# A change to a kernel

A Trainium2 kernel in raw Bass. Each change is traced through the code before it is run; then its result is given, and at the end why.

## The inputs

From the reference program:

~~~python
D_MODEL = 1024
BATCH = 1
SEQ = 256
DEPTH = 1
CHUNK = 64
Q_BLOCK = 128
MIX_WIDTH = D_MODEL
POOL_WIDTH = MIX_WIDTH // 2
POOL_WINDOWS = (2, 4, 8, 16)
POOL_GROUPS = len(POOL_WINDOWS)
POOL_GROUP_DIM = POOL_WIDTH // POOL_GROUPS
ATTN_WIDTH = MIX_WIDTH - POOL_WIDTH
DIFF_HEAD_DIM = 64
V_HEAD_DIM = 2 * DIFF_HEAD_DIM
N_DIFF_HEADS = ATTN_WIDTH // V_HEAD_DIM
IN_WIDTH = POOL_WIDTH + 3 * ATTN_WIDTH
D_FF = 2816
CONV_WIDTH = 3
ROPE_THETA = 10000.0
EPS = 1e-6
D_MIX = 2 * D_MODEL
SSD_WIDTH = D_MIX // 2
SSD_HEAD_DIM = 64
SSD_HEADS = SSD_WIDTH // SSD_HEAD_DIM
SSD_GROUPS = 2
SSD_STATE = 128
SSD_CONV = 4
SSD_XBC = SSD_WIDTH + 2 * SSD_GROUPS * SSD_STATE
ML_WIDTH = D_MIX - SSD_WIDTH
ML_HEADS = 8
ML_HEAD_DIM = ML_WIDTH // ML_HEADS
ML_CONV = 4
IN_COLS = (SSD_WIDTH + SSD_XBC + SSD_HEADS) + (4 * ML_WIDTH + 2 * ML_HEADS)
MOE_GROUPS = 4
EXPERTS_PER_GROUP = 8
N_EXPERTS = MOE_GROUPS * EXPERTS_PER_GROUP
TOP_K = 2
D_EXPERT = D_MODEL // 2
STAB_INIT = -1e30
def setup_inputs(seed=0):
    out = dict(first_inputs(seed))
    for name, value in second_inputs(seed + 1).items():
        if name != "x":
            out[name + "_2"] = value
    return out
def setup_inputs(seed=0):
    import zlib
    import numpy as np
    out = dict(_drawn_inputs(seed))
    spreads = {}
    factors = {'lambda_k2': 4.926,
     'conv_b': 2.695,
     'ml_conv_b_2': 3.43,
     'ml_i_bias_2': 64.0,
     'ml_norm_w_2': 12.517,
     'router_e_b_2': 24.151,
     'norm_f_w_2': 8.023,
     'lambda_q1': 3.803,
     'ssd_conv_b_2': 4.544,
     'ssd_norm_w_2': 4.34,
     'norm2_w_2': 3.085,
     'router_g_b_2': 5.183}
    for name, (base, spread) in spreads.items():
        noise = np.random.default_rng([zlib.crc32(name.encode()), seed]).standard_normal(out[name].shape)
        drawn = base * np.exp(spread * noise) if base else spread * noise
        out[name] = __import__('jax').numpy.asarray(drawn.astype(out[name].dtype))
    for name, factor in factors.items():
        out[name] = (out[name] * factor).astype(out[name].dtype)
    return out
~~~

## The kernel

This version passes the check below. Parts that the changes do not touch are left out, as marked.

~~~python
from contextlib import ExitStack
import numpy as np
import concourse.bass as bass
from concourse import mybir
P = 128
T = 2
S = 256
D = 1024
ALU = mybir.AluOpType
ACT = mybir.ActivationFunctionType
F32 = mybir.dt.float32
F32R = mybir.dt.float32r
I32 = mybir.dt.int32
AX = mybir.AxisListType.X
EPS = 1e-6
# ... lines 16 to 53 left out
def constants():
# ... lines 55 to 82 left out
    return c, pool.reshape(P, 1536)
KS = 0.25 * 128 ** -0.5
NSC = 64 ** -0.5
NG = FF // 2
LEAST = 4
# ... lines 88 to 97 stand in the diff
V_ROUTE = numbered(["h2l", "ge2", "mm", "units", "dm", "gates"])
A_ROUTE = numbered(["h2h", "ge2", "dm"])
# ... lines 100 to 109 stand in the diff
FT0 = numbered([("up", g) for g in range(NG)] + [("xbc", c) for c in range(6)]
               + [(n, c) for c in range(4) for n in ("mq", "mk")])
CVT = numbered([("xbc", c, f) for c in range(6) for f in range(2)]
# ... lines 113 to 162 left out
        self.sem, self.n = sem, 0
    def up(self):
        self.n += 1
        return self.sem
def bc(ap, *shape):
    return ap.broadcast_to(list(shape))
def build(nc, a, out):
    ctx = ExitStack()
    with ctx:
        def sb(name, *shape, dt=F32):
            return ctx.enter_context(nc.sbuf_tensor(name, [P, *shape], dt))
        def sem(name):
            return ctx.enter_context(nc.semaphore("s_" + name))
# ... lines 176 to 178 left out
        HTH, HTL = sb("HTH", 8, S, dt=F32R), sb("HTL", 8, S, dt=F32R)
        MXH, MXL = sb("MXH", 8, S, dt=F32R), sb("MXL", 8, S, dt=F32R)
        wsh, wsl = sb("wsh", 288, dt=F32R), sb("wsl", 288, dt=F32R)
        cn = sb("cn", NCN)
        pt = sb("pt", NPT)
        br = sb("br", NBR)
        X = sb("X", T, D)
        H = sb("H", T, D)
        TMP = sb("TMP", 2, 512)
# ... lines 188 to 190 left out
        bank = [ctx.enter_context(nc.psum_tensor(f"bank{i}", [P, 512], F32)) for i in range(8)]
# ... lines 192 to 200 left out
        ident, slt, ux = const("ident", 128), const("slt", 128), const("ux", 384)
        def ptcol(name, i=0, n=1):
            return pt[:, PT[name] + i:PT[name] + i + n]
# ... lines 204 to 214 left out
        mx, nm, sums, rr = small(4), small(4), small(4), small(4)
        os_, orr = small(8), small(8)
# ... lines 217 to 226 left out
        ZZ, XBCT, XS, VV = big(0, T, D), big(2048, 12, S), big(5120, T, D), big(7168, T, D)
        pool_a = BIG[:, 9216:10752]
        pool_w = BIG[:, 10752:11264].rearrange("p (g c) -> p g c", g=4)
        ang, kk, kc = (XBCT[:, 0, 64 * i:64 * i + 64].rearrange("p (t f) -> p t f", t=T) for i in range(3))
# ... lines 231 to 243 left out
        OG = XBCT[:, 0:8, :].rearrange("p (t a) b -> p t (a b)", t=T)
# ... lines 245 to 249 left out
        YM = XS
# ... lines 251 to 280 left out
        XCH, XCL = ([v[:, 4 * i:4 * i + 4, :].rearrange("p a (b c) -> p (a b) c", c=128) for i in range(2)]
                    for v in (MXH, MXL))
        HIH, HIL = ([HTH[:, o + i:o + i + 1, :].rearrange("p a (b c) -> p (a b) c", c=128)
                     for i in range(2)] for o in (0, 2))
        SG = [cvf[:, i * 512:(i + 1) * 512] for i in range(2)]
# ... lines 286 to 299 stand in the diff
            return (0 if kind == "mq" else 8) + 2 * c + f, QKT[:, 4 * (c % 2) + (2 if kind == "mk" else 0) + f, :]
        d_x = [sem(f"d_x{t}") for t in range(T)]
        d_cn, d_cn2, d_pt, d_pos, d_br, d_pa, d_pw, d_gb, d_wsm, d_iota, d_wrt, d_gbf, d_out = (
# ... lines 303 to 305 left out
        p_used, p_cols, p_tok0, p_rt, p_score, p_pmean, p_pmix, p_prob, p_av, p_ft0, p_sp, p_spT, p_cb, p_xsT = (
# ... lines 307 to 310 left out
        a_wh, a_sq, a_h1, a_colh, a_rot, a_vcp, a_pcp, a_rtc, a_lam, a_ex, a_atc, a_pmc, a_pmh, a_osq, a_upi, a_sil, \
            a_uph = (sem("a_" + n) for n in ("wh", "sq", "h1", "colh", "rot", "vcp", "pcp", "rtc", "lam", "ex", "atc",
                                             "pmc", "pmh", "osq", "upi", "sil", "uph"))
        a_cvi, a_cvs, a_cth, a_whs, a_sptv, a_ln, a_aexp, a_zs, a_xsc, a_sege, a_vv, a_og, a_gsq, a_emx, a_stc, a_ogt, \
            a_nexp, a_csq = (sem("a_" + n) for n in ("cvi", "cvs", "cth", "whs", "sptv", "ln", "aexp", "zs", "xsc",
# ... lines 316 to 324 stand in the diff
                                                  "gz", "gn", "dd", "nmx", "sv", "ymd", "cen", "gh", "xa"))
        v_route, v_sel, v_xst, v_gm, v_xc, v_gs, v_hid, v_hil, v_yg, v_yl, v_fo = (
            sem("v_" + n) for n in ("route", "sel", "xst", "gm", "xc", "gs", "hid", "hil", "yg", "yl", "fo"))
# ... lines 328 to 330 left out
        def sync(e):
            def load_piece(i, src):
                if i >= RAW:
                    if is_whole(i - RAW):
                        e.wait_ge(p_used, i - RAW + 1)
                    else:
                        e.wait_ge(v_wl, splits_before(i - RAW) + 1)
                dst = raw[i % RAW][:, :].rearrange("p (k n) -> p k n", k=src.shape[1])
                e.dma_start(dst, src).then_inc(d_raw[i % RAW], 16)
# ... lines 340 to 392 left out
            for t in range(T):
                e.wait_ge(v_fo, t + 1)
                e.dma_start(out[t * P:(t + 1) * P, :], X[:, t, :]).then_inc(d_out, 16)
            e.wait_ge(d_out, 16 * T)
        def scalar(e):
            own = Count(own_a)
            def split(i):
# ... lines 400 to 402 left out
                e.activation(WH[i % HL][:, :], raw[i % RAW][:, :], ACT.Copy).then_inc(a_wh, 1)
# ... lines 404 to 408 left out
                    e.activation(cvf, X[:, t, :], ACT.Square, accum_out=ss[:, t:t + 1]).then_inc(a_sq, 1)
# ... lines 410 to 423 stand in the diff
                else:
                    e.wait_ge(p_used, piece + 1)
            e.dma_start(br[:, :], a["br"].partition_broadcast(P)).then_inc(d_br, 16)
            e.dma_start(pool_a, a["pool_a"]).then_inc(d_pa, 16)
# ... lines 428 to 434 stand in the diff
                e.wait_ge(v_ang, i + 1)
# ... lines 436 to 438 left out
            for t in range(T):
                evac("v", t, PI["v", 1])
                e.activation(VV[:, t, 0:512], bank[4 + t][:, :], ACT.Copy).then_inc(a_vcp, 1)
            for t in range(T):
                for c in range(2):
                    e.wait_ge(p_rt, 2 * t + c + 1)
                    e.activation(RT8[:, 4 * c:4 * c + 4, t * 128:(t + 1) * 128],
                                 bank[6 + c][:, :].rearrange("p (k s) -> p k s", k=4), ACT.Copy).then_inc(a_rtc, 1)
            e.wait_ge(v_lam, 1)
            e.activation(lm[:, 2:4], lm[:, 0:2], ACT.Exp).then_inc(a_lam, 1)
            def soft(h):
                for n in range(2):
# ... lines 451 to 454 left out
                    for i, (c0, c1) in enumerate(HALF_C):
                        e.activation(sx[:, c0:c1], sx[:, c0:c1], ACT.Exp, bias=nm[:, 2 * n + i:2 * n + i + 1],
                                     scale=NSC, accum_out=sums[:, 2 * n + i:2 * n + i + 1]).then_inc(a_ex, 1)
# ... lines 458 to 476 left out
            for g in range(4):
                e.wait_ge(p_pmean, g + 1)
                e.activation(dT[:, g, :], bank[2 + g % 2][:, 0:256], ACT.Copy).then_inc(a_pmc, 1)
# ... lines 480 to 489 left out
            for t in range(T):
# ... lines 491 to 502 stand in the diff
                    split(PI["gate", g] + 2)
                    split(PI["val", g] + 2)
                    for f in range(2):
# ... lines 506 to 512 left out
                        for half in range(2):
                            c = 22 * half + j
                            e.activation(ub[:, half, :], bank[w][:, half * 256:half * 256 + 256], ACT.Identity,
                                         bias=ptcol("conv_b", c), scale=ptcol("conv_w", 88 + c)).then_inc(a_upi, 1)
# ... lines 517 to 521 left out
                        e.activation(MXH[:, 2 * (g % 2) + f, :], ub[:, 1, :], ACT.Copy).then_inc(a_uph, 1)
                if 0 < g < NG:
                    split(PI["down", g - 1] + 2)
# ... lines 525 to 531 stand in the diff
                             else ("ml_conv_w_2", "ml_conv_b_2", 16))
                for f in range(2):
# ... lines 534 to 546 left out
                    e.activation(u, bank[banks[f]][:, 0:256], ACT.Identity, bias=ptcol(cb, j),
                                 scale=ptcol(cw, 3 * n + j)).then_inc(a_cvi, 1)
# ... lines 549 to 588 left out
            for h in range(17):
                if h < 16:
# ... lines 591 to 593 left out
                    e.activation(EE[h % 3], bank[4 + h % 2][:, 0:384], ACT.Exp).then_inc(a_sege, 1)
                if h % 2 == 0 and h < 16:
                    n, kh = fill[h // 2]
                    split(PI[n, kh] + 2)
                    if kh:
                        c = int(n[1])
                        for t in range(T):
                            evac(n, t, PI[n, 1])
                            if n[0] == "v":
                                e.activation(VV[:, t, c * 512:(c + 1) * 512], bank[6 + t][:, :],
                                             ACT.Copy).then_inc(a_vv, 1)
                            else:
                                e.activation(OG[:, t, c * 512:(c + 1) * 512], bank[6 + t][:, :],
                                             ACT.Copy).then_inc(a_og, 1)
# ... lines 608 to 615 stand in the diff
                for t, (c0, c1) in enumerate(HALF_C):
                    e.activation(DD[h % 2][:, c0:c1], DD[h % 2][:, c0:c1], ACT.Exp,
                                 bias=nmx[:, t, h:h + 1]).then_inc(a_emx, 1)
            def ml_turned(h):
# ... lines 620 to 622 left out
                e.activation(ST[h % 2], bank[MLY[h]][:, 0:384], ACT.Copy).then_inc(a_stc, 1)
            def centre_squares(g):
                for t in range(T):
                    e.wait_ge(v_cen, 2 * g + t + 1)
                    e.activation(TMP[:, t, :].rearrange("p (h c) -> p h c", h=4), heads4(YM, t, g),
                                 ACT.Square).then_inc(a_csq, 1)
# ... lines 629 to 636 stand in the diff
                if h < 6:
# ... lines 638 to 651 left out
                if h == 3:
                    e.wait_ge(a_og, 4)
                    e.activation(OG, OG, ACT.Tanh, scale=0.5).then_inc(a_ogt, 1)
                elif h == 4:
                    e.activation(nmx[:, :, 0:4], nmx[:, :, 0:4], ACT.Exp).then_inc(a_nexp, 1)
# ... lines 657 to 671 stand in the diff
            e.wait_ge(a_h1, HROW["n2"])
            e.activation(H2H, H[:, :, :], ACT.Copy).then_inc(a_route, 1)
            e.wait_ge(p_sp, 2)
            e.activation(TMP[0:36, 1, 0:256], bank[4][0:36, 0:256], ACT.Copy).then_inc(a_sptv, 1)
# ... lines 676 to 687 left out
            for k in range(8):
                w = GATB[2 * k]
                e.wait_ge(p_gat, 2 * k + 1)
                e.activation(XST[k // 4][:, k % 4, 0:NS // 2], bank[w][:, 0:NS // 2], ACT.Copy,
                             scale=ptcol("norm2_w_2", k)).then_inc(a_xst, 1)
# ... lines 693 to 753 left out
            for j in range(NT):
                for hf in range(2):
                    i = 2 * j + hf
                    e.activation(WH[i // 4][:, (i % 4) * 512:(i % 4 + 1) * 512], YACC[hf][:, j, :],
                                 ACT.Copy).then_inc(a_yh, 1)
            squares("out", (v_xadd, v_xadd), (10, 12))
        def vector(e):
            own = Count(own_v)
            def split(i):
                e.wait_ge(a_wh, splits_before(i) + 1)
                r, h, l = raw[i % RAW][:, :], WH[i % HL], WL[i % HL]
                e.tensor_tensor(l[:, :], r, h[:, :].bitcast(F32), ALU.subtract).then_inc(v_wl, 1)
            def mean_eps(dst, src, n):
                return e.tensor_scalar(dst, src, 1.0 / n, EPS, ALU.mult, ALU.add)
            def row0(name):
                for t in range(T):
                    e.wait_ge(a_sq, SQ[name, t])
# ... lines 771 to 801 stand in the diff
                else:
                    e.wait_ge(p_used, piece + 1)
            def add_to_x(banks):
                for i, b in enumerate(banks):
# ... lines 806 to 813 stand in the diff
            e.tensor_copy(posf, sm[:, 0:2].bitcast(I32)).then_inc(own.up(), 1)
            e.wait_ge(d_cn, 16)
            e.wait_ge(own.sem, own.n)
            for t in range(T):
                e.tensor_scalar(ang[:, t, :], const("invf", 32), posf[:, t:t + 1], None,
# ... lines 819 to 822 left out
            for dst, kb, off_ in ((sin, kk, 0.0), (cos, kc, 0.25)):
                if not off_:
                    e.wait_ge(own.sem, own.n)
                e.tensor_scalar(kb, ang, 1.0 / 6.283185307179586, off_, ALU.mult, ALU.add).then_inc(own.up(), 1)
                e.wait_ge(own.sem, own.n)
                e.tensor_scalar(kb, kb, MAGIC, None, ALU.add).then_inc(own.up(), 1)
# ... lines 829 to 841 left out
            def rope(c, t):
                src = bank[4 + 2 * c + t][:, :].rearrange("p (g f) -> p g f", f=32)
# ... lines 844 to 849 left out
                else:
                    e.wait_ge(v_rope, k)
                e.tensor_tensor(A, src, cb, ALU.mult).then_inc(own.up(), 1)
                e.tensor_tensor(B, src, sbb, ALU.mult).then_inc(v_ropm, 1)
# ... lines 854 to 856 left out
                e.wait_ge(v_ropm, k + 1)
                e.tensor_tensor(o[:, :, 0, :], Av[:, :, 0, :], Bv[:, :, 1, :], ALU.subtract)
                e.tensor_tensor(o[:, :, 1, :], Bv[:, :, 0, :], Av[:, :, 1, :], ALU.add).then_inc(v_rope, 1)
            for c in range(2):
                split(2 * c + 2)
                split(2 * c + 3)
                for t in range(T):
                    rope(c, t)
            split(6)
# ... lines 866 to 872 stand in the diff
                e.tensor_tensor(lt, br[:, 128 * i:128 * i + 64], br[:, 128 * i + 64:128 * i + 128],
# ... lines 874 to 877 left out
                else:
                    e.reduce_sum(lm[:, 1:2], lt, AX).then_inc(v_lam, 1)
            e.wait_ge(a_lam, 1)
            e.tensor_tensor(lm[:, 4:5], lm[:, 3:4], lm[:, 2:3], ALU.subtract).then_inc(own.up(), 1)
            e.wait_ge(own.sem, own.n)
            e.tensor_scalar(lm[:, 5:6], lm[:, 4:5], -0.2, None, ALU.add).then_inc(own.up(), 1)
# ... lines 884 to 914 left out
            def pool_mix(g):
# ... lines 916 to 919 left out
                e.tensor_scalar(tv, bank[2 + g % 2][:, 0:256], ptcol("pool_scale", g), None,
                                ALU.mult).then_inc(v_pmv, 1)
                e.wait_ge(a_pmh, g + 1)
                e.tensor_tensor(MXL[:, g, :], tv, MXH[:, g, :].bitcast(F32), ALU.subtract).then_inc(v_pml, 1)
# ... lines 924 to 933 left out
            for t in range(T):
                o = bank[t][:, :].rearrange("p (h c) -> p h c", h=4)
                ov = orr[:, 4 * t:4 * t + 4]
# ... lines 937 to 959 stand in the diff
                    split(PI["gate", g] + 2)
                    split(PI["val", g] + 2)
                    for f in range(2):
# ... lines 963 to 979 left out
                        e.tensor_tensor(MXL[:, 2 * (g % 2) + f, :], ub[:, 1, :],
                                        MXH[:, 2 * (g % 2) + f, :].bitcast(F32), ALU.subtract).then_inc(v_mxl, 1)
# ... lines 982 to 985 left out
            for t in range(T):
                e.wait_ge(a_sq, SQ["fin", t])
                mean_eps(rs[:, t:t + 1], ss[:, t:t + 1], D).then_inc(v_ms, 1)
            e.wait_ge(d_gb, 16)
            for t in range(T):
                e.wait_ge(g_rstd, RSTD["fin", t])
# ... lines 992 to 998 stand in the diff
                for f in range(2):
# ... lines 1000 to 1002 left out
                    b = bank[banks[f]]
# ... lines 1004 to 1064 left out
            def group_norm(g):
                e.wait_ge(a_gsq, 2 * g + 2)
                mean_eps(grs[:, 2 * g:2 * g + 2], gss[:, 2 * g:2 * g + 2], 512).then_inc(v_ms, 1)
                e.wait_ge(g_rstd, RSTD[f"ssd{g}"])
                for t in range(T):
                    yv = XS[:, t, g * 512:(g + 1) * 512]
                    e.tensor_scalar(yv, yv, grs[:, 2 * g + t:2 * g + t + 1], None, ALU.mult).then_inc(v_gn, 1)
            fill = [(n, kh) for n in ("v0", "v1", "o0", "o1") for kh in range(2)]
            e.wait_ge(v_cbv, 2)
            for h in range(17):
                if h < 16:
                    e.wait_ge(a_sege, h + 1)
                    e.tensor_tensor(EE[h % 3], EE[h % 3], CB[:, h // 8, :], ALU.mult).then_inc(v_ww, 1)
                if h % 2 == 0 and h < 16:
                    split(PI[fill[h // 2]] + 2)
                if h == 9:
                    gated(0)
# ... lines 1082 to 1094 stand in the diff
                DDi = DD[h % 2]
                e.wait_ge(p_mld, h + 1)
                if h > 1:
                    e.wait_ge(p_mlT, h - 1)
                e.tensor_tensor(DDi, bank[4 + h % 2][:, 0:384], const("neg", 384), ALU.add).then_inc(v_dd, 1)
                e.wait_ge(v_dd, h + 1)
# ... lines 1101 to 1139 left out
            def centre(g, after):
# ... lines 1141 to 1146 left out
                for t in range(T):
# ... lines 1148 to 1152 left out
                    mean_eps(va[:, b, :], va[:, b, :], 128).then_inc(v_ms, 1)
            def gate_heads(g):
                for t in range(T):
                    yv, ov = heads4(YM, t, g), heads4(OG, t, g)
                    e.wait_ge(g_rstd, RSTD[f"ml{g}", t])
                    e.tensor_tensor(yv, yv, ov, ALU.mult).then_inc(own.up(), 1)
                for t in range(T):
                    yv = heads4(YM, t, g)
                    e.wait_ge(own.sem, own.n - 1 + t)
                    e.scalar_tensor_tensor(out=yv, in0=yv, scalar=0.5,
                                           in1=bc(va[:, 2 * t + g, :].unsqueeze(2), P, 4, 128), op0=ALU.mult,
                                           op1=ALU.mult).then_inc(v_gh, 1)
# ... lines 1165 to 1172 stand in the diff
                ml_sums(h)
# ... lines 1174 to 1189 left out
                if h == 3:
                    e.wait_ge(a_ogt, 1)
                    e.tensor_scalar(OG, OG, 1.0, None, ALU.add).then_inc(own.up(), 1)
                elif h == 4:
                    divide(0)
                    mu_done = own.n
                elif h == 5:
# ... lines 1197 to 1211 stand in the diff
            e.tensor_tensor(H2L, H[:, :, :], H2H.bitcast(F32), ALU.subtract).then_inc(v_route, 1)
            e.wait_ge(p_spT, 2)
            e.wait_ge(v_route, V_ROUTE["h2l"])
            for t in range(T):
                e.tensor_tensor(L[:, t, :], bank[5][:, t * 64:t * 64 + 36], brow("router_g_b_2", 36),
                                ALU.add).then_inc(own.up(), 1)
# ... lines 1218 to 1382 left out
            def unit(u):
# ... lines 1384 to 1387 left out
                for k in range(2):
                    xs4 = XST[k].rearrange("p k (t c) -> p k t c", t=NT)
                    dh, dl = XCH[u % 2][:, 4 * k:4 * k + 4, :], XCL[u % 2][:, 4 * k:4 * k + 4, :]
# ... lines 1391 to 1516 left out
        def tensor(e):
# ... lines 1518 to 1521 left out
            def warm(n, w):
                for _ in range(n):
                    e.matmul(bank[w][:, 0:128], ident, ident, start=True, stop=True)
            def piece(i, k):
                e.wait_ge(v_wl, splits_before(i) + 1)
                return [v[i % HL][:, :].rearrange("p (k n) -> p k n", k=k) for v in (WH, WL)]
            def transpose4(w, src):
# ... lines 1529 to 1543 stand in the diff
                    if free:
                        e.wait_ge(free[t][0], free[t][1])
                    for k in range(4):
                        ts = slice(t * 128, (t + 1) * 128)
                        p = three(bank[banks[t]][:, :], lh[:, 4 * kh + k, ts], ll[:, 4 * kh + k, ts], wh[:, k, :],
# ... lines 1549 to 1553 left out
            def feature_tiles(i, banks, c, free, half, between=None):
                wh, wl = piece(i, 8)
                for f in range(2):
                    if free:
                        e.wait_ge(free[f][0], free[f][1])
                    for k in range(8):
                        fs = slice(f * 128, (f + 1) * 128)
                        p = three(bank[banks[f]][:, c:c + 256], wh[:, k, fs], wl[:, k, fs], HTH[:, k, :],
                                  HTL[:, k, :], k == 0, k == 7)
                    if f:
                        p.then_inc(p_used, 1)
                    elif half:
                        p.then_inc(p_ft0, 1)
# ... lines 1567 to 1575 stand in the diff
            tok_half(HTH, HTL, PI["v", 0], 0, (4, 5), ((v_ropm, 1), (v_ropm, 2)))
            tok_half(HTH, HTL, PI["v", 1], 1, (4, 5), tok0=True)
            for t in range(T):
                for c in range(2):
                    e.wait_ge(v_rope, 2 * c + t + 1)
                    if t:
                        e.wait_ge(a_rtc, c + 1)
                    else:
                        e.wait_ge(v_ropm, 3 + c)
# ... lines 1585 to 1645 left out
            av(3)
# ... lines 1647 to 1662 stand in the diff
                    feature_tiles(PI["gate", g], ws, 0,
                                  ((v_upt, 2 * g - 3), (v_upt, 2 * g - 2)) if g > 1 else (), False)
                    feature_tiles(PI["val", g], ws, 256, (), True)
                if g:
                    wh, wl = piece(PI["down", g - 1], 2)
                    for f in range(2):
                        j, s = 2 * (g - 1) + f, 2 * ((g - 1) % 2) + f
                        e.wait_ge(v_mxl, j + 1)
                        for t in range(T):
                            for hf in range(2):
                                ts, hs = slice(t * 128, (t + 1) * 128), slice(hf * 512, (hf + 1) * 512)
                                p = three(bank[2 * t + hf][:, :], MXH[:, s, ts], MXL[:, s, ts], wh[:, f, hs],
# ... lines 1675 to 1683 stand in the diff
                              ((v_cvt, k - 4), (v_cvt, k - 3)) if c > 1 else (), True)
# ... lines 1685 to 1709 left out
            for t in range(T):
                for b in range(2):
# ... lines 1712 to 1715 left out
                    for k in range(4):
                        m = e.transpose(bank[4 + b][:, k * 128:(k + 1) * 128],
                                        XBCT[:, 4 * b + k, t * 128:(t + 1) * 128], ident)
                    m.then_inc(p_xsT, 1)
            tok_half(HTH, HTL, PI["z1", 0], 0, (6, 7), ((a_zs, 1), (a_zs, 2)))
            tok_half(HTH, HTL, PI["z1", 1], 1, (6, 7), tok0=True)
            def ssd_seg(h):
# ... lines 1723 to 1732 stand in the diff
                e.matmul(b[:, 0:256], la[:, 0:128], ux[:, 0:256], start=True, stop=False)
                e.matmul(b[:, 128:256], la[:, 256:384], ux[:, 0:128], start=False, stop=True)
                e.matmul(b[:, 256:384], la[:, 128:256], ux[:, 0:128], start=True, stop=True).then_inc(p_seg, 1)
            def ssd_y(h):
                hb, hc, ee = h // 8, (h % 8) * 64, EE[h % 3]
                xd0, xd1 = XDT[:, 0, h * 64:(h + 1) * 64], XDT[:, 1, h * 64:(h + 1) * 64]
                e.wait_ge(v_ww, h + 1)
# ... lines 1740 to 1745 left out
            for h in range(17):
                if h < 16:
                    ssd_seg(h)
                if h % 2 == 0 and h < 16:
                    n, kh = fill[h // 2]
                    tok_half(HTH, HTL, PI[n, kh], kh, (6, 7), () if kh else fill_free[n], tok0=kh)
# ... lines 1752 to 1767 stand in the diff
                e.matmul(b[:, 0:128], ux[:, 0:128], R[:, 0:128], start=True, stop=True)
# ... lines 1769 to 1771 left out
            def ml_s(h):
# ... lines 1773 to 1779 stand in the diff
                    e.wait_ge(a_stc, h)
# ... lines 1781 to 1783 left out
            def ml_y(h):
                if h < 7:
                    e.wait_ge(v_dd, h + 2)
# ... lines 1787 to 1800 left out
            def conv(kind, c, free, between=None):
                feature_tiles(PI[kind, c], (6, 7), 0, free, True, between)
            def cvt_free(kind, c):
                k = CVT[kind, c, 0]
                return (v_cvt, k - 2), (v_cvt, k - 1)
# ... lines 1806 to 1818 stand in the diff
                ml_s(h)
                if h < 6:
                    kind, c = "mk" if h % 2 else "mq", h // 2 + 1
                    free = ((v_xa, 1), (v_xa, 2)) if h == 5 else cvt_free(kind, c)
                    conv(kind, c, free, lambda h=h: ml_y(h))
                    ml_v(h)
                if h == 4:
                    e.wait_ge(v_coll, COL["ssd1", 1])
# ... lines 1827 to 1829 left out
                if h == 6:
                    k = CVT["mk", 3, 0]
                    tok_half(MXH, MXL, PI["wm1", 0], 0, (6, 7), ((v_cvt, k), (v_cvt, k + 1)))
                if h == 7:
                    tok_half(MXH, MXL, PI["wm1", 1], 1, (6, 7), tok0=True)
                if h > 5:
# ... lines 1836 to 1856 stand in the diff
            bw = bank[6]
# ... lines 1858 to 1902 left out
            def down(u, i):
                wh, wl = piece(i, 2)
# ... lines 1905 to 1921 left out
            def unit(u):
# ... lines 1923 to 1926 left out
                for b in range(2):
# ... lines 1928 to 1931 left out
                    for kh in range(2):
                        wh, wl = piece(i, 4)
# ... lines 1934 to 1969 left out
        block = ctx.enter_context(nc.Block())
# ... lines 1971 to 2004 left out
~~~

## The check

Each version is built for the chip and then run in the instruction-level simulator with its race detector on. The run must end, and the outputs must be finite and agree with the reference within bounds. A version can fail by a data race, a semaphore race, a deadlock, NaN or inf, wrong values, a read of memory that it has not written, or a refusal by the build. The simulator fills memory that was never written with NaN and refuses most reads of bytes that still belong to an earlier tile. The race detector takes semaphore waits and drains, with what follows from them, as order. Queue order serves between TensorE's matmuls and transposes, except in the row-tile case below; on another engine it does not order a compute instruction's write after an earlier compute instruction's read, whatever the distance. It also counts as data races, when nothing orders them, two engines on one PSUM bank and 32-partition quadrant, reads included; two matmuls from different row tiles of one tiling mode into one bank and quadrant; and two Pool instructions in which different Q7 cores both read or both write the same 16 partitions, the cores being counted from each operand's start partition. A wait on an engine's compute instruction covers its earlier compute instructions. Most reads of SBUF or PSUM bytes last written under another tensor's name are refused, padding included.

## Change 1, to the kernel above

~~~diff
--- before.py
+++ after.py
@@ -88,10 +88,8 @@
 HALF_C = ((0, 128), (128, 384))
 def numbered(names):
     return {n: i + 1 for i, n in enumerate(names)}
-COL = numbered([(s, t, b) for s in ("mix",) for t in range(T) for b in range(2)] + [("attn", t) for t in range(T)]
-               + [(s, t, b) for s in ("ffn", "n1") for t in range(T) for b in range(2)]
-               + [(s, t) for s in ("ssd0", "ssd1", "ml0", "ml1") for t in range(T)]
-               + [("n2", t, b) for t in range(T) for b in range(2)])
+COL = numbered([(s, j) for s in ("mix", "attn", "ffn", "n1", "ssd0", "ssd1", "ml0", "ml1", "n2")
+                for j in range(4 if s in ("mix", "ffn", "n1", "n2") else 2)])
 RSTD = numbered([(s, t) for s in ("mix", "attn", "ffn", "fin", "n1") for t in range(T)] + ["ssd0", "ssd1"]
                 + [(s, t) for s in ("ml0", "ml1", "n2", "out") for t in range(T)])
 SQ = numbered([(s, t) for s in ("mix", "ffn", "fin", "n1", "n2", "out") for t in range(T)])
@@ -100,10 +98,6 @@
 P_ROUTE = numbered(["counts", "gates"])
 HROW = numbered(["mix", "ffn", "n1", "n2"])
 TOK0 = numbered(["q", "k", "v", "p", "z0", "z1", "v0", "v1", "o0", "o1", "wm0", "wm1", "we0", "we1"])
-COLJ = {n: (n[2] if len(n) == 3 else n[1]) for n in COL}
-COLJ.update({("ssd0", 0): 0, ("ssd0", 1): 0})
-COLJ.update({(s, t): 1 - t for s in ("ssd1", "ml0", "ml1") for t in range(T)})
-COLJ.update({("n2", t, b): 1 - b for t in range(T) for b in range(2)})
 MLS = [4, 5, 4, 5, 4, 5, 4, 4]
 MLY = [5, 4, 5, 4, 5, 4, 5, 5]
 GATB = [7, 0, 1, 2, 3, 4, 5, 6] * 2
@@ -286,14 +280,10 @@
         GU = [(0, 1), (2, 3)]
         TBK, YB = 4, (6, 7)
         tri, ones = ux[:, 0:128], ux[:, 128:256]
-        def cols4(v):
-            return v.rearrange("p (k c) -> p k c", k=4)
         def heads4(v, t, g):
             return v[:, t, g * 512:(g + 1) * 512].rearrange("p (h c) -> p h c", h=4)
         def sx_of(h, n):
             return Sx[:, ((h % 2) * 2 + n) * 384:((h % 2) * 2 + n + 1) * 384]
-        def col_dst(name, dh, dl, t, b):
-            return [d[:, 4 * b:4 * b + 4, t * 128:(t + 1) * 128] for d in (dh, dl)]
         def conv_tile(kind, c, f):
             if kind == "xbc":
                 return 2 * c + f, XBCT[:, 2 * c + f, :]
@@ -316,9 +306,9 @@
                                                      "sege", "vv", "og", "gsq", "emx", "stc", "ogt", "nexp", "csq"))
         a_route, a_xst, a_selT, a_xch, a_sg, a_hih, a_tmpc, a_yh = (
             sem("a_" + n) for n in ("route", "xst", "selT", "xch", "sg", "hih", "tmpc", "yh"))
-        v_wl, v_ms, v_h0, v_colv, v_coll, v_ang, v_ropm, v_rope, v_lam, v_nm, v_rec, v_sm, v_pmv, v_pml, v_ors, v_on, \
+        v_wl, v_ms, v_h0, v_coll, v_ang, v_ropm, v_rope, v_lam, v_nm, v_rec, v_sm, v_pmv, v_pml, v_ors, v_on, \
             v_xadd, v_upg, v_upt, v_upm, v_mxl, v_fx = (
-                sem("v_" + n) for n in ("wl", "ms", "h0", "colv", "coll", "ang", "ropm", "rope", "lam", "nm", "rec",
+                sem("v_" + n) for n in ("wl", "ms", "h0", "coll", "ang", "ropm", "rope", "lam", "nm", "rec",
                                         "sm", "pmv", "pml", "ors", "on", "xadd", "upg", "upt", "upm", "mxl", "fx"))
         v_cvt, v_qk, v_wsl, v_gv, v_lem, v_lf, v_adt, v_cbv, v_xd, v_ww, v_gz, v_gn, v_dd, v_nmx, v_sv, v_ymd, v_cen, \
             v_gh, v_xa = (sem("v_" + n) for n in ("cvt", "qk", "wsl", "gv", "lem", "lf", "adt", "cbv", "xd", "ww",
@@ -410,14 +400,13 @@
             def row1(name):
                 e.wait_ge(g_rstd, RSTD[name, 1])
                 e.activation(H[:, 1, :], X[:, 1, :], ACT.Copy, scale=rs[:, 1:2]).then_inc(a_h1, 1)
-            def col_hi(block, dh):
-                j = COLJ[block]
-                e.wait_ge(v_colv, COL[block])
-                e.activation(dh, cols4(TMP[:, j, :]), ACT.Copy).then_inc(a_colh, 1)
-            def columns(name, dh):
-                for t in range(T):
-                    for b in range(2):
-                        col_hi((name, t, b), dh[:, 4 * b:4 * b + 4, t * 128:(t + 1) * 128])
+            def columns(name, gname, k0, banks, dh):
+                for j, w in enumerate(banks):
+                    e.wait_ge(p_cols, COL[name, j])
+                    for i in range(2):
+                        k = k0 + 2 * j + i
+                        e.activation(dh[:, 2 * j + i, :], bank[w][:, i * 256:(i + 1) * 256], ACT.Copy,
+                                     scale=ptcol(gname, k)).then_inc(a_colh, 1)
             def evac(name, t, piece):
                 if t == 0:
                     e.wait_ge(p_tok0, TOK0[name])
@@ -428,7 +417,7 @@
             e.dma_start(pool_w, a["pool_w"].rearrange("g c d -> c g d")).then_inc(d_pw, 16)
             squares("mix", d_x, (16, 16))
             row1("mix")
-            columns("mix", HTH)
+            columns("mix", "norm_mix_g", 0, (4, 5, 6, 7), HTH)
             split(0)
             split(1)
             for i, dst in enumerate((sin, cos)):
@@ -491,12 +480,11 @@
                 if t:
                     e.wait_ge(v_ors, t)
                 e.activation(sqv, bank[t][:, :], ACT.Square).then_inc(a_osq, 1)
-            for t in range(T):
-                col_hi(("attn", t), MXH[:, 4:8, t * 128:(t + 1) * 128])
+            columns("attn", "attn_norm_g", 0, (2, 3), MXH[:, 4:8, :])
             split(12)
             squares("ffn", (v_xadd, v_xadd), (2, 4))
             row1("ffn")
-            columns("ffn", HTH)
+            columns("ffn", "norm_ffn_g", 0, (6, 7, 4, 5), HTH)
             split(13)
             for g in range(NG + 1):
                 if g < NG:
@@ -525,7 +513,7 @@
             squares("fin", (v_xadd, v_xadd), (6, 8))
             squares("n1", (v_fx, v_fx), (1, 2))
             row1("n1")
-            columns("n1", HTH)
+            columns("n1", "norm1_w_2", 0, (4, 5, 6, 7), HTH)
             split(PI["xbc", 0] + 1)
             def conv(kind, c, banks):
                 cw, cb, n = (("ssd_conv_w_2", "ssd_conv_b_2", 12) if kind == "xbc"
@@ -608,8 +596,7 @@
                 if h == 9:
                     gated_squares(0)
                 elif h == 13:
-                    for t in range(T):
-                        col_hi(("ssd0", t), MXH[:, 0:4, t * 128:(t + 1) * 128])
+                    columns("ssd0", "ssd_norm_w_2", 0, (4, 5), MXH[:, 0:4, :])
             gated_squares(1)
             def ml_exp(h):
                 e.wait_ge(v_nmx, h + 1)
@@ -629,8 +616,7 @@
             conv("mq", 0, (6, 7))
             conv("mk", 0, (6, 7))
             ml_exp(0)
-            for t in range(T):
-                col_hi(("ssd1", t), MXH[:, 4:8, t * 128:(t + 1) * 128])
+            columns("ssd1", "ssd_norm_w_2", 4, (5, 4), MXH[:, 4:8, :])
             for h in range(8):
                 if h < 7:
                     ml_exp(h + 1)
@@ -657,15 +643,13 @@
                 elif h == 5:
                     centre_squares(0)
                 elif h == 6:
-                    for t in range(T):
-                        col_hi(("ml0", t), HTH[:, 0:4, t * 128:(t + 1) * 128])
+                    columns("ml0", "ml_norm_w_2", 0, (0, 2), HTH[:, 0:4, :])
             split(PI["we", 0, 0] + 2)
             split(PI["we", 1, 0] + 2)
-            for t in range(T):
-                col_hi(("ml1", t), HTH[:, 4:8, t * 128:(t + 1) * 128])
+            columns("ml1", "ml_norm_w_2", 4, (0, 2), HTH[:, 4:8, :])
             squares("n2", (v_xa, v_xa), (7, 8))
             row1("n2")
-            columns("n2", HTH)
+            columns("n2", "norm2_w_2", 0, (4, 5, 6, 7), HTH)
             e.wait_ge(d_wrt, 16)
             e.activation(wsh[:, 0:288], wr_raw, ACT.Copy).then_inc(a_whs, 1)
             e.wait_ge(v_h0, HROW["n2"])
@@ -771,31 +755,15 @@
                     mean_eps(rs[:, t:t + 1], ss[:, t:t + 1], D).then_inc(v_ms, 1)
                 e.wait_ge(g_rstd, RSTD[name, 0])
                 e.tensor_scalar(H[:, 0, :], X[:, 0, :], rs[:, 0:1], None, ALU.mult).then_inc(v_h0, 1)
-            def col_scale(block, w, gname, b):
-                j = COLJ[block]
-                e.wait_ge(p_cols, COL[block])
-                e.tensor_tensor(cols4(TMP[:, j, :]), cols4(bank[w][:, :]),
-                                bc(ptcol(gname, 4 * b, 4).unsqueeze(2), P, 4, 128), ALU.mult).then_inc(v_colv, 1)
-            def col_lo(block, dh, dl):
-                j = COLJ[block]
-                e.wait_ge(a_colh, COL[block])
-                e.tensor_tensor(dl, cols4(TMP[:, j, :]), dh.bitcast(F32), ALU.subtract).then_inc(v_coll, 1)
-            def columns(name, gname, w0):
-                blocks = [(name, t, b) for t in range(T) for b in range(2)]
-                for i, (_, t, b) in enumerate(blocks):
-                    if COL[blocks[i]] > 2:
-                        e.wait_ge(v_coll, COL[blocks[i]] - 2)
-                    col_scale(blocks[i], 4 + (w0 + i) % 4, gname, b)
-                    if i:
-                        _, t, b = blocks[i - 1]
-                        col_lo(blocks[i - 1], *col_dst(name, HTH, HTL, t, b))
-                col_lo(blocks[3], *col_dst(name, HTH, HTL, 1, 1))
-            def half_columns(name, banks, gname, b, dh, dl):
-                for t in range(T):
-                    e.wait_ge(v_coll, COL[name, t] - 2)
-                    col_scale((name, t), banks[t], gname, b)
-                for t in range(T):
-                    col_lo((name, t), *col_dst(name, dh, dl, t, b))
+            def columns(name, gname, k0, banks, dh, dl):
+                for j, w in enumerate(banks):
+                    e.wait_ge(a_colh, 2 * COL[name, j])
+                    for i in range(2):
+                        m = e.scalar_tensor_tensor(out=dl[:, 2 * j + i, :], in0=bank[w][:, i * 256:(i + 1) * 256],
+                                                   scalar=ptcol(gname, k0 + 2 * j + i),
+                                                   in1=dh[:, 2 * j + i, :].bitcast(F32), op0=ALU.mult,
+                                                   op1=ALU.subtract)
+                    m.then_inc(v_coll, 1)
             def evac(name, t, piece):
                 if t == 0:
                     e.wait_ge(p_tok0, TOK0[name])
@@ -806,8 +774,7 @@
                     xv = X[:, i // 2, (i % 2) * 512:(i % 2 + 1) * 512]
                     e.tensor_tensor(xv, bank[b][:, :], xv, ALU.add).then_inc(v_xadd, 1)
             row0("mix")
-            e.wait_ge(d_pt, 16)
-            columns("mix", "norm_mix_g", 0)
+            columns("mix", "norm_mix_g", 0, (4, 5, 6, 7), HTH, HTL)
             split(0)
             split(1)
             e.wait_ge(d_pos, 16)
@@ -866,7 +833,6 @@
             split(7)
             lt = TMP[:, 0, 0:64]
             e.wait_ge(d_br, 16)
-            e.wait_ge(v_coll, COL["mix", 1, 1])
             for i in range(2):
                 if i:
                     e.wait_ge(own.sem, own.n)
@@ -937,23 +903,16 @@
                 e.wait_ge(a_osq, t + 1)
                 e.reduce_sum(os_[:, 4 * t:4 * t + 4], sqv.rearrange("p (h c) -> p h c", h=4), AX).then_inc(v_ors, 1)
                 e.wait_ge(v_ors, t + 1)
-                mean_eps(ov, os_[:, 4 * t:4 * t + 4], 128).then_inc(v_ms, 1)
+                e.tensor_scalar(ov, os_[:, 4 * t:4 * t + 4], 1.0 / (128 * 0.64), EPS / 0.64, ALU.mult, ALU.add).then_inc(v_ms, 1)
                 e.wait_ge(g_rstd, RSTD["attn", t])
-                e.tensor_scalar(ov, ov, 0.8, None, ALU.mult).then_inc(own.up(), 1)
-                e.wait_ge(own.sem, own.n)
                 e.tensor_tensor(H[:, t, 0:512].rearrange("p (h c) -> p h c", h=4), o,
                                 bc(ov.unsqueeze(2), P, 4, 128), ALU.mult).then_inc(v_on, 1)
-            for t in range(T):
-                e.wait_ge(v_pml, 3 + t)
-                col_scale(("attn", t), 2 + t, "attn_norm_g", 0)
-            for t in range(T):
-                ts = slice(t * 128, (t + 1) * 128)
-                col_lo(("attn", t), MXH[:, 4:8, ts], MXL[:, 4:8, ts])
+            columns("attn", "attn_norm_g", 0, (2, 3), MXH[:, 4:8, :], MXL[:, 4:8, :])
             split(12)
             e.wait_ge(p_used, PI["wo", 1, 1] + 1)
             add_to_x((4, 6, 5, 7))
             row0("ffn")
-            columns("ffn", "norm_ffn_g", 2)
+            columns("ffn", "norm_ffn_g", 0, (6, 7, 4, 5), HTH, HTL)
             split(13)
             for g in range(NG + 1):
                 if g < NG:
@@ -992,7 +951,7 @@
                 e.scalar_tensor_tensor(out=X[:, t, :], in0=X[:, t, :], scalar=rs[:, t:t + 1], in1=gb, op0=ALU.mult,
                                        op1=ALU.mult).then_inc(v_fx, 1)
             row0("n1")
-            columns("n1", "norm1_w_2", 0)
+            columns("n1", "norm1_w_2", 0, (4, 5, 6, 7), HTH, HTL)
             split(PI["xbc", 0] + 1)
             def conv(kind, c, banks):
                 cw, n = ("ssd_conv_w_2", 12) if kind == "xbc" else ("ml_conv_w_2", 16)
@@ -1082,13 +1041,7 @@
                 elif h == 11:
                     group_norm(0)
                 elif h == 13:
-                    d0 = [col_dst("ssd0", MXH, MXL, t, 0) for t in range(T)]
-                    e.wait_ge(v_ww, 9)
-                    col_scale(("ssd0", 0), 4, "ssd_norm_w_2", 0)
-                    col_lo(("ssd0", 0), *d0[0])
-                    e.wait_ge(v_coll, COL["ssd0", 0])
-                    col_scale(("ssd0", 1), 5, "ssd_norm_w_2", 0)
-                    col_lo(("ssd0", 1), *d0[1])
+                    columns("ssd0", "ssd_norm_w_2", 0, (4, 5), MXH[:, 0:4, :], MXL[:, 0:4, :])
             gated(1)
             group_norm(1)
             def ml_max(h):
@@ -1165,8 +1118,7 @@
             conv("mq", 0, (6, 7))
             conv("mk", 0, (6, 7))
             ml_max(0)
-            e.wait_ge(v_ww, 16)
-            half_columns("ssd1", (5, 4), "ssd_norm_w_2", 1, MXH, MXL)
+            columns("ssd1", "ssd_norm_w_2", 4, (5, 4), MXH[:, 4:8, :], MXL[:, 4:8, :])
             for h in range(8):
                 if h < 7:
                     ml_max(h + 1)
@@ -1197,15 +1149,15 @@
                     centre(0, mu_done)
                 elif h == 6:
                     gate_heads(0)
-                    half_columns("ml0", (0, 2), "ml_norm_w_2", 0, HTH, HTL)
+                    columns("ml0", "ml_norm_w_2", 0, (0, 2), HTH[:, 0:4, :], HTL[:, 0:4, :])
             split(PI["we", 0, 0] + 2)
             split(PI["we", 1, 0] + 2)
-            half_columns("ml1", (0, 2), "ml_norm_w_2", 1, HTH, HTL)
+            columns("ml1", "ml_norm_w_2", 4, (0, 2), HTH[:, 4:8, :], HTL[:, 4:8, :])
             for c in range(2):
                 for t in range(T):
                     x_add(f"we{c}", t, 6 - 2 * c + t, c, PI["we", c, 1])
             row0("n2")
-            columns("n2", "norm2_w_2", 0)
+            columns("n2", "norm2_w_2", 0, (4, 5, 6, 7), HTH, HTL)
             e.wait_ge(a_whs, 2)
             e.tensor_tensor(wsl[:, 0:288], wr_raw, wsh[:, 0:288].bitcast(F32), ALU.subtract).then_inc(v_wsl, 1)
             e.wait_ge(a_route, A_ROUTE["h2h"])
@@ -1529,15 +1481,19 @@
                 for k in range(4):
                     m = e.transpose(bank[w][:, k * 128:(k + 1) * 128], src[:, k * 128:(k + 1) * 128], ident)
                 return m
-            def columns(name, w0):
-                for t in range(T):
-                    if t:
-                        e.wait_ge(a_h1, HROW[name])
-                    else:
-                        e.wait_ge(v_h0, HROW[name])
-                    for b in range(2):
-                        w = 4 + (w0 + 2 * t + b) % 4
-                        transpose4(w, H[:, t, b * 512:(b + 1) * 512]).then_inc(p_cols, 1)
+            def columns(src, banks, ready, free=()):
+                for t in range(T):
+                    e.wait_ge(ready[t][0], ready[t][1])
+                    for j, w in enumerate(banks):
+                        if t == 0 and free:
+                            e.wait_ge(free[j][0], free[j][1])
+                        for i in range(2):
+                            m = e.transpose(bank[w][:, i * 256 + t * 128:i * 256 + (t + 1) * 128],
+                                            src[:, t, (2 * j + i) * 128:(2 * j + i + 1) * 128], ident)
+                        if t:
+                            m.then_inc(p_cols, 1)
+            def norm_columns(name, banks):
+                columns(H, banks, ((v_h0, HROW[name]), (a_h1, HROW[name])))
             def tok_half(lh, ll, i, kh, banks, free=(), tok0=False):
                 wh, wl = piece(i, 4)
                 for t in range(T):
@@ -1567,9 +1523,9 @@
                     if f == 0 and between:
                         between()
             e.wait_ge(d_cn, 16)
-            columns("mix", 0)
+            norm_columns("mix", (4, 5, 6, 7))
             warm(30, 0)
-            e.wait_ge(v_coll, COL["mix", 1, 1])
+            e.wait_ge(v_coll, COL["mix", 3])
             for c, n in enumerate("qk"):
                 for kh in range(2):
                     tok_half(HTH, HTL, PI[n, kh], kh, (4 + 2 * c, 5 + 2 * c), tok0=kh)
@@ -1647,16 +1603,14 @@
             e.wait_ge(v_pml, 4)
             for c in range(2):
                 tok_half(MXH, MXL, PI["wo", c, 0], 0, (4 + 2 * c, 5 + 2 * c))
-            for t in range(T):
-                e.wait_ge(v_on, t + 1)
-                transpose4(2 + t, H[:, t, 0:512]).then_inc(p_cols, 1)
+            columns(H, (2, 3), ((v_on, 1), (v_on, 2)))
             e.wait_ge(v_coll, COL["attn", 1])
             for c in range(2):
                 tok_half(MXH, MXL, PI["wo", c, 1], 1, (4 + 2 * c, 5 + 2 * c))
             warm(18, 0)
-            columns("ffn", 2)
+            norm_columns("ffn", (6, 7, 4, 5))
             warm(14, 0)
-            e.wait_ge(v_coll, COL["ffn", 1, 1])
+            e.wait_ge(v_coll, COL["ffn", 3])
             for g in range(NG + 1):
                 if g < NG:
                     ws = (4, 5) if g % 2 else (6, 7)
@@ -1675,9 +1629,9 @@
                                           wl[:, f, hs], j == 0, j == FF - 1)
                     p.then_inc(p_used, 1)
             warm(36, 7)
-            columns("n1", 0)
+            norm_columns("n1", (4, 5, 6, 7))
             warm(14, 0)
-            e.wait_ge(v_coll, COL["n1", 1, 1])
+            e.wait_ge(v_coll, COL["n1", 3])
             for c in range(6):
                 k = CVT["xbc", c, 0]
                 feature_tiles(PI["xbc", c], (6, 7) if c % 2 else (4, 5), 0,
@@ -1723,10 +1677,8 @@
                 la, b = LA[h % 2], bank[4 + h % 2]
                 if h < 2:
                     e.wait_ge(a_xsc, 3 + h)
-                elif h == 14:
-                    e.wait_ge(v_colv, COL["ssd0", 0])
-                elif h == 15:
-                    e.wait_ge(v_colv, COL["ssd0", 1])
+                elif h > 13:
+                    e.wait_ge(v_coll, COL["ssd0", h - 14])
                 else:
                     e.wait_ge(a_sege, h - 1)
                 e.wait_ge(g_la, h + 1)
@@ -1752,16 +1704,13 @@
                 if h:
                     ssd_y(h - 1)
                 if h == 13:
-                    for t in range(T):
-                        e.wait_ge(a_sege, 13 + t)
-                        e.wait_ge(v_gn, t + 1)
-                        transpose4(4 + t, XS[:, t, 0:512]).then_inc(p_cols, 1)
+                    columns(XS[:, :, 0:512], (4, 5), ((v_gn, 1), (v_gn, 2)), ((a_sege, 13), (a_sege, 14)))
             def ml_d(h):
                 R, b = RR[h % 2], bank[4 + h % 2]
                 if h == 0:
                     e.wait_ge(a_sege, 15)
                 elif h == 1:
-                    e.wait_ge(v_colv, COL["ssd1", 0])
+                    e.wait_ge(v_coll, COL["ssd1", 0])
                 else:
                     e.wait_ge(v_sv, h - 1)
                 e.wait_ge(g_mr, h + 1)
@@ -1773,7 +1722,7 @@
                 b, s = bank[MLS[h]], 4 * ((h // 2) % 2) + h % 2
                 q, k = QKT[:, s, :], QKT[:, s + 2, :]
                 if h == 0:
-                    e.wait_ge(v_colv, COL["ssd1", 1])
+                    e.wait_ge(v_coll, COL["ssd1", 1])
                 elif h == 7:
                     e.wait_ge(v_sv, 7)
                 else:
@@ -1806,13 +1755,7 @@
             conv("mq", 0, ((a_og, 3), (a_og, 4)))
             conv("mk", 0, cvt_free("mk", 0))
             ml_d(0)
-            for t in range(T):
-                e.wait_ge(v_gn, 3 + t)
-                if t:
-                    e.wait_ge(v_dd, 1)
-                else:
-                    e.wait_ge(a_sege, 16)
-                transpose4(5 - t, XS[:, t, 512:1024]).then_inc(p_cols, 1)
+            columns(XS[:, :, 512:1024], (5, 4), ((v_gn, 3), (v_gn, 4)), ((a_sege, 16), (v_dd, 1)))
             for h in range(8):
                 if h < 7:
                     ml_d(h + 1)
@@ -1836,21 +1779,17 @@
                     ml_y(h)
                     ml_v(h)
                 if h == 6:
-                    for t in range(T):
-                        e.wait_ge(v_gh, 1 + t)
-                        transpose4(2 * t, YM[:, t, 0:512]).then_inc(p_cols, 1)
+                    columns(YM[:, :, 0:512], (0, 2), ((v_gh, 1), (v_gh, 2)))
             e.wait_ge(v_coll, COL["ml0", 1])
             tok_half(HTH, HTL, PI["we", 0, 0], 0, (6, 7), ((v_xa, 3), (v_xa, 4)))
             tok_half(HTH, HTL, PI["we", 1, 0], 0, (4, 5), ((v_sv, 8), (a_stc, 8)))
-            for t in range(T):
-                e.wait_ge(v_gh, 3 + t)
-                transpose4(2 * t, YM[:, t, 512:1024]).then_inc(p_cols, 1)
+            columns(YM[:, :, 512:1024], (0, 2), ((v_gh, 3), (v_gh, 4)), ((v_coll, COL["ml0", 0]), (v_coll, COL["ml0", 1])))
             e.wait_ge(v_coll, COL["ml1", 1])
             for c in range(2):
                 tok_half(HTH, HTL, PI["we", c, 1], 1, (6 - 2 * c, 7 - 2 * c), tok0=True)
-            columns("n2", 0)
+            norm_columns("n2", (4, 5, 6, 7))
             warm(14, 0)
-            e.wait_ge(v_coll, COL["n2", 1, 1])
+            e.wait_ge(v_coll, COL["n2", 3])
             small_proj(36, 2)
             small_turn(36, 2)
             e.wait_ge(v_route, V_ROUTE["mm"])
~~~

### Trace

1. Hunks in order.
 - `COL` becomes (name, j), four or two entries per name. `COLJ`, `cols4`, `col_dst` and `v_colv` go.
 - Scalar: `columns` now reads PSUM banks with `scale=ptcol(gname, k)` and writes `dh`, two `a_colh` per j. Callers: mix, attn, ffn, n1, ssd0, ssd1, ml0, ml1, n2.
 - Vector: `col_scale`/`col_lo` become one `scalar_tensor_tensor` per 256 columns, one `v_coll` per j. `e.wait_ge(d_pt, 16)` goes, as do the `v_coll` wait before `lt`, the `v_pml` and `v_ww` waits, and the separate 0.8 multiply.
 - Tensor: `columns` packs two k blocks of 256 columns per bank, one `p_cols` per j at t=1. Waits on `v_colv` become waits on `v_coll`.

2. Counts. For mix, `COL` runs 1..4, attn 5..6, ffn 7..10, n1 11..14, ssd0 15..16, and n2 ends at 26. Does the tensor side post as many? `if t: m.then_inc(p_cols, 1)` posts once per j: 4 for mix, 2 for attn. Scalar posts two per j, and Vector waits `a_colh` at 2, 4, 6, 8 for mix, 10 and 12 for attn, 52 for the last. Vector's `m.then_inc(v_coll, 1)` gives 4 after mix, equal to `COL["mix", 3]`. The counts agree.

3. Addresses. For j=1, i=1, t=1 the transpose reads columns 384:512 of `src[:, 1]` and writes bank columns 384:512. Scalar reads `bank[w][:, 256:512]` into `dh[:, 3, :]` with scale column k0+3. For ssd1 k0=4, and `MXH[:, 4:8, :]` receives k 4..7. Each bank gets 512 fp32, one full 2 KiB bank. Every index lands where the matmuls read it.

4. Arithmetic. `in0*scalar - in1` is x·g minus the rounded high part, as before. The folded 0.8: 1/sqrt((s/128+EPS)/0.64) equals 0.8/sqrt(s/128+EPS), provided the `g_rstd` producer takes the reciprocal root in place; that producer is left out, but the old line multiplied its result by 0.8 directly. The values agree. The new Vector operation has one PSUM tensor input, which the Trainium skill's PSUM page permits.

5. Can Scalar and Vector meet in one bank? Scalar reads bank w after `p_cols`; Vector waits `a_colh, 2 * COL[name, j]`, after both Scalar reads. TensorE moves to another bank meanwhile. For mix, `tok_half` into banks 4..7 follows `v_coll, COL["mix", 3]`. No pair of engines shares a bank here.

6. Bank release at ssd0: banks 4 and 5 wait `a_sege` 13 and 14, the reads of h=12 and h=13. `ssd_seg(14)` waits `v_coll, COL["ssd0", 0]`, so Vector, the last reader of bank 4, is done; h=15 takes entry 1, bank 5. Scalar reaches `columns("ssd0")` after its own `a_sege` 14, so no cycle forms.

7. ssd1 uses banks (5, 4) with free `a_sege` 16 and `v_dd` 1; `ml_d(0)` fills bank 4 and Vector's `ml_max(0)` reads it before Vector's `columns`. `ml_d(1)` into bank 5 waits entry 0, and `ml_s(0)` into bank 4 waits entry 1. The mapping holds.

8. ml0 writes both banks 0 and 2 after `v_gh` 1, where bank 2 formerly came after `v_gh` 2. Vector's work for heads 0 to 3, `divide(0)` and `centre(0, ...)`, comes earlier in Vector's stream than `v_gh` 1, and a wait on it covers those instructions. ml1 adds waits on both ml0 `v_coll` values. For n2, `row0` follows all the `x_add` reads of banks 4..7. For attn, `v_pml` 4 precedes the transposes into banks 2 and 3.

9. `TMP`: the columns no longer use it, so the removed wait before `lt` guarded reads and writes that no longer exist. This removal is harmless.

10. `d_pt`: who orders the load of `pt` before its first reader? The removed line stood in Vector directly before `columns("mix", ...)`:
 `e.wait_ge(d_pt, 16)`.
 The first reader is now Scalar's `e.activation(dh[:, 2 * j + i, :], bank[w]..., scale=ptcol(gname, k))`, where `ptcol` is a slice of `pt`, written by the DMA that `d_pt` counts.

11. Scalar's path to it: three DMA issues (`br`, `pool_a`, `pool_w`), `squares("mix", d_x, (16, 16))`, `row1("mix")`, then `columns`. On the printed lines its waits are `d_x[t]`, `g_rstd` and `p_cols`. None is `d_pt`. Only the bodies at 400 to 402 and 404 to 408 are unprinted: the first belongs to `split`, called after the columns, and the second to `squares`, which is passed `d_x`.

12. Could the order come indirectly? `p_cols` 1 follows TensorE's `v_h0`, `a_h1` and `e.wait_ge(d_cn, 16)`, a different load. `v_h0` follows Vector's `row0`, whose printed waits are `a_sq` and `g_rstd`. The old Vector wait sat after `row0` and before the first `pt` read, so on the printed lines nothing earlier supplied it. The Trainium skill's DMA page says DMAs are not ordered by queue and that only the completion semaphore's full count shows the data landed. So `d_x` reaching 16 proves nothing about `pt` here.

13. Vector's `scalar=ptcol(...)` waits `a_colh`, which inherits whatever order Scalar had: none toward the `pt` load. It has the same gap.

14. Forecast. Counts, banks, indices and arithmetic hold on the printed lines. The fault is the unordered pair: the DMA write of `pt` against Scalar's scale read in the mix columns, then Vector's. The detector goes by ordering, so it needs no late arrival to report this. If the bytes happened to be late, an unwritten read would be the alternative, but the race is present on every schedule. A data race is expected first; the residual doubt is a `d_pt` wait in an omitted line.

Verdict before the run: it fails with a data race (chance of passing: 10 in 100).

### Result

The version failed with a data race.

~~~text
RaceCondition: Single-core race (core 0)
READ(pt) without proper synchronization with prior op WRITE(pt) that updates s_d_pt to 16, but this READ only waited on s_d_pt >= 0. The prior op is SDMA packets on HWDGE queue of SP (qSPDynamicHW) engines 0,1,2,3,4,5,6,7,8,9,10,11,12,13,14,15 (#3 on engine 0).
Prior Instruction I-55 :  SP DMACopy out=[dt.float32@pt_set:[[372, 128], [1, 372]]] in=[dt.float32@in_pt_set:[[372, 128], [1, 372]]] queue=qSPDynamicHW mode=Copy oob_is_err=True cce_op=AluOpType.bypass single_packet=False ant_dge_precooked=True  update:S[s_d_pt]+=16
Current Instruction I-1548 : ACT Activation wait:S[s_p_cols]>=1 out=[dt.float32r@HTH_set:[[2048, 128], [1, 256]]] in=[dt.float32@bank4_set:[[512, 128], [1, 256]], 0, dt.float32@pt_set:[[372, 128], [1, 1]], 0] func=ActivationFunctionType.Copy  update:S[s_a_colh]++1
~~~

## Trying a fix

Steps 10 to 13 found this fault. I-55 is the load whose `s_d_pt` reaches 16; I-1548 is Scalar's first mix activation, reading `pt` after `s_p_cols` 1 with `s_d_pt` at 0. Scalar must wait `d_pt` there; Vector then inherits that order through `a_colh`.

~~~diff
--- before.py
+++ after.py
@@ -418,4 +418,5 @@
             squares("mix", d_x, (16, 16))
             row1("mix")
+            e.wait_ge(d_pt, 16)
             columns("mix", "norm_mix_g", 0, (4, 5, 6, 7), HTH)
             split(0)
~~~

Scalar's wait for the full 16 orders its first scale read after the load, and Vector's `a_colh` wait for 2 carries that order on, as do later waits. No count changes, and the load does not depend on the columns, so no cycle is expected. The remaining risk is a hidden second fault, most likely an omitted reader of bank 2 before the ml0 transposes, or the left-out `g_rstd` producer for the folded 0.8. Chance of passing: 85 in 100.

The patched version passed the check.

The run confirms that the one wait cures the fault: Scalar's scale reads now follow the load, and Vector's follow Scalar's. The simulator alone ran the patched version, not a chip. The rest of the change stays; Scalar now starts the mix columns only after `pt` has landed, as its first read requires. The risks named over left-out lines, bank 2 and `g_rstd`, did not appear. That the load of `pt` does not depend on the columns also rested on left-out lines, those of `sync`; the run ended without a deadlock, which bears it out. The 0 in the message is the count that the read waited for, not the value that `s_d_pt` held. Scalar's own wait is also not the only possible place: a `d_pt` wait on TensorE before the first `p_cols` would order the same read through that semaphore, though that version was not run.

## Why change 1 failed

The rule is the one on the Trainium skill's DMA page: the full completion count alone shows that a load has landed. Before the change, Vector's own `e.wait_ge(d_pt, 16)` protected its scaling, and Scalar read the scaled copy in `TMP` after `v_colv`, not `pt`.

By that page a chip could also read `pt` before the load lands and scale by stale values; whether the load is late in practice was not run.

The trace in hindsight. The cause was the one forecast. Steps 10 to 12 decided it: the new first reader on Scalar, and no indirect order to replace the deleted wait.

Recounted: `COL` ends at 26, Scalar posts 52 on `a_colh`, and ssd0 holds entries 15 and 16.

Step 11 rested partly on unprinted bodies, and step 4 on the unprinted `g_rstd` producer. The message settles the first. The patched version keeps the folded 0.8 and the packed banks and passes, which bears out step 4 and the bank releases of steps 5 to 8 for the simulator only. Step 13's Vector gap closes with the repair, through `a_colh`.

To carry over. When a change gives a DMA-loaded table a reader on another engine, whether or not the old engine's wait stays, check that each reader is ordered after the load, as by a wait on the load's full completion count, directly or through a chain.
